# A change to a kernel

A Trainium2 kernel in raw Bass. Each change is traced through the code before it is run; then its result is given, and at the end why.

## The inputs

From the reference program:

~~~python
D_MODEL = 2048
BATCH = 1
SEQ = 256
DEPTH = 2
HEAD_DIM = 128
N_HEADS = D_MODEL // HEAD_DIM
H_DIFF = N_HEADS // 4
H_FOX = (N_HEADS - H_DIFF) // 2
H_DIL = N_HEADS - H_FOX - H_DIFF
DIFF_QK_DIM = HEAD_DIM // 2
DIFF_V_DIM = HEAD_DIM
DIL_PATTERNS = ((128, 1), (512, 4), (2048, 16))
Q_BLOCK = 128
NUM_BUCKETS = 32
MAX_DISTANCE = 2048
D_FF = 4 * D_MODEL
N_MOD = 6
RMS_EPS = 1e-6
FOX_QKV = 3 * H_FOX * HEAD_DIM
DIL_QKV = 3 * H_DIL * HEAD_DIM
DIFF_QK = 4 * H_DIFF * DIFF_QK_DIM
DIFF_V = H_DIFF * DIFF_V_DIM
P_IN = FOX_QKV + H_FOX + DIL_QKV + DIFF_QK + DIFF_V
SPLIT_IDX = [FOX_QKV, FOX_QKV + H_FOX, FOX_QKV + H_FOX + DIL_QKV, FOX_QKV + H_FOX + DIL_QKV + DIFF_QK]
kernel_name = "hybrid_fox_dilated_diff_adaln"
_drawn_inputs = setup_inputs
def setup_inputs(seed: int = 0) -> dict:
    key = jax.random.key(seed)
    ks = jax.random.split(key, 18)
    f32 = jnp.float32
    nrm = lambda k, shape, s: jax.random.normal(k, shape, f32) * s
    return {
        "x": nrm(ks[0], (BATCH, SEQ, D_MODEL), 1.0),
        "c": nrm(ks[1], (BATCH, D_MODEL), 1.0),
        "w_ada": nrm(ks[2], (DEPTH, D_MODEL, N_MOD * D_MODEL), 0.5 * D_MODEL ** -0.5),
        "b_ada": nrm(ks[3], (DEPTH, N_MOD * D_MODEL), 0.02),
        "norm1_g": 1.0 + nrm(ks[4], (DEPTH, D_MODEL), 0.05),
        "w_in": nrm(ks[5], (DEPTH, D_MODEL, P_IN), D_MODEL ** -0.5),
        "b_forget": 2.0 + nrm(ks[6], (DEPTH, H_FOX), 0.5),
        "lambda_q1": nrm(ks[7], (DEPTH, DIFF_QK_DIM), 0.1),
        "lambda_k1": nrm(ks[8], (DEPTH, DIFF_QK_DIM), 0.1),
        "lambda_q2": nrm(ks[9], (DEPTH, DIFF_QK_DIM), 0.1),
        "lambda_k2": nrm(ks[10], (DEPTH, DIFF_QK_DIM), 0.1),
        "diff_subln_g": 1.0 + nrm(ks[11], (DEPTH, DIFF_V_DIM), 0.05),
        "w_out": nrm(ks[12], (DEPTH, D_MODEL, D_MODEL), D_MODEL ** -0.5),
        "norm2_g": 1.0 + nrm(ks[13], (DEPTH, D_MODEL), 0.05),
        "w_mlp1": nrm(ks[14], (DEPTH, D_MODEL, D_FF), D_MODEL ** -0.5),
        "w_mlp2": nrm(ks[15], (DEPTH, D_FF, D_MODEL), D_FF ** -0.5),
        "rel_table": nrm(ks[16], (NUM_BUCKETS, H_DIL + H_DIFF), 0.5),
        "final_norm_g": 1.0 + nrm(ks[17], (D_MODEL,), 0.05),
    }
def setup_inputs(seed=0):
    import zlib
    import numpy as np
    out = dict(_drawn_inputs(seed))
    spreads = {}
    factors = {'lambda_q1': 3.587,
     'lambda_k1': 5.643,
     'lambda_q2': 8.0,
     'lambda_k2': 7.144,
     'diff_subln_g': 4.45}
    for name, (base, spread) in spreads.items():
        noise = np.random.default_rng([zlib.crc32(name.encode()), seed]).standard_normal(out[name].shape)
        drawn = base * np.exp(spread * noise) if base else spread * noise
        out[name] = __import__('jax').numpy.asarray(drawn.astype(out[name].dtype))
    for name, factor in factors.items():
        out[name] = (out[name] * factor).astype(out[name].dtype)
    return out
~~~

## The kernel

This version passes the check below. Parts that the changes do not touch are left out, as marked.

~~~python
from contextlib import ExitStack
import math
import numpy as np
import concourse.bass as bass
from concourse import mybir
F32 = mybir.dt.float32
F32R = mybir.dt.float32r
ALU = mybir.AluOpType
ACT = mybir.ActivationFunctionType
AX_X = mybir.AxisListType.X
P = 128
D = 2048
S = 256
DEPTH = 2
TB = S // P
KT = D // P
HD = 128
H_FOX, H_DIL, H_DIFF = 6, 6, 4
DQK = 64
D_FF = 4 * D
# ... lines 21 to 24 left out
NB = H_DIL + H_DIFF
# ... lines 26 to 28 left out
RING = 4
GROUPS = 48
FF0 = 16
PART = 1024
# ... lines 33 to 38 left out
NORM_BANKS = (4, 5, 2, 3, 6, 7, 4, 5)
B_T, B_Y, B_M = 4, 6, 7
TILES_0, TILES_1 = [1] * 8, [2] * 4 + [0] * 4
TILES_B = [[1] * 6 + [0] * 2, [1] * 6 + [0] * 2, [1] * 4 + [0] * 4]
TILES_11 = [1] * 6 + [0] * 2
TILES_OUT = [1] * 10 + [0] * 2 + [1] * 16 + [0] * 4
# ... lines 45 to 50 stand in the diff
             + [(j, k) for j in (2, 3) for k in range(CH)])
def lam_init(layer):
    return 0.8 - 0.6 * math.exp(-0.3 * layer)
def shape_constants():
    dist = np.arange(-(P - 1), 2 * P)
# ... lines 56 to 68 left out
    kinds = np.zeros((2, NB), np.float32)
# ... lines 70 to 77 left out
def trunk(nc, x, c, w_ada, b_ada, norm1_g, w_in, b_forget, lambda_q1, lambda_k1, lambda_q2, lambda_k2,
          diff_subln_g, w_out, norm2_g, w_mlp1, w_mlp2, rel_table, final_norm_g,
          hot, kinds, causal, tri, ident, flip, out):
    with ExitStack() as ctx:
# ... lines 82 to 84 left out
        def sem(name):
            return ctx.enter_context(nc.semaphore(name))
        x_res = sb("x_res", [P, TB, D])
# ... lines 88 to 90 left out
        ada_raw = sb("ada_raw", [P, 4, PART])
        ada_acc = sb("ada_acc", [P, 2, PART])
        w_raw = sb("w_raw", [P, RING, 2, N])
        w_hi, w_lo = sb("w_hi", [P, RING, 2, N], F32R), sb("w_lo", [P, RING, 2, N], F32R)
        area = sb("area", [P, 7168])
        bias = sb("bias", [P, NB, S])
        ident_sb, tri_sb = sb("ident_sb", [P, P]), sb("tri_sb", [P, P])
        causal_sb = sb("causal_sb", [P, S])
        ones, minus = sb("ones", [P, S]), sb("minus", [H_FOX, P])
        cols = sb("cols", [P, 80])
# ... lines 101 to 106 left out
        ssq, ssum, msq, rstd = sb("ssq", [P, TB, 2]), sb("ssum", [P, TB]), sb("msq", [P, TB]), sb("rstd", [P, TB])
# ... lines 108 to 112 left out
        ps = ctx.enter_context(nc.psum_tensor("ps", [P, 8, 512], F32))
        qkv = area[:, 0:3072].rearrange("p (g t n) -> p g t n", g=3, t=TB)
        q_t, k_t = area[:, 3072:3584], area[:, 3584:4096]
        z = area[:, 4096:5632].rearrange("p (m n) -> p m n", n=384)
        f_row = area[:, 5376:5632]
        f_one = area[:, 4864:5376].rearrange("p (a n) -> p a n", a=2)
        pair_bias = f_one
        p_t = area[:, 5632:6400].rearrange("p (a n) -> p a n", a=2)
        y32 = area[:, 6400:6912]
        fx, fa, fe, fl, fm, lf = (area[0:H_FOX, 3072 + S * n:3072 + S * (n + 1)] for n in range(6))
        u_tok = area[:, 4096:5120].rearrange("p (t n) -> p t n", t=TB)
        u32 = area[:, 5120:6144].rearrange("p (b n) -> p b n", b=2)
        gated = area[:, 0:1024].rearrange("p (t n) -> p t n", t=TB)
        squares = area[:, 1024:2560], area[:, 2560:3072]
        xn = area[:, 4096:6144].rearrange("p (b t n) -> p b t n", b=2, t=TB)
        h32 = area[:, 6144:7168].rearrange("p (b n) -> p b n", b=2)
        final_g = ada_acc[:, :, :].rearrange("p s n -> p (s n)")
# ... lines 130 to 135 stand in the diff
        lam_sb = area[:, 1024:1536].rearrange("p (a l d) -> p a l d", a=4, l=DEPTH)
        lam_junk = area[:, 1536:1792].rearrange("p (a d) -> p a d", a=4)
        w_landed = [sem(f"w_landed{s}") for s in range(RING)]
        w_rounded = sem("w_rounded")
        w_split = sem("w_split")
# ... lines 141 to 146 stand in the diff
        mod_out = sem("mod_out")
        out_act = sem("out_act")
        out_dve = sem("out_dve")
        gated_done = sem("gated_done")
        x_first = sem("x_first")
        sq_done = sem("sq_done")
        stat_sum, stat_ms, stat_rstd = sem("stat_sum"), sem("stat_ms"), sem("stat_rstd")
        gsc_done = sem("gsc_done")
        xn_done = sem("xn_done")
        xt_done = sem("xt_done")
        h_even, h_odd = sem("h_even"), sem("h_odd")
        h_rounded, h_split = sem("h_rounded"), sem("h_split")
        wf_landed, wf_rounded, wf_split = sem("wf_landed"), sem("wf_rounded"), sem("wf_split")
        f_logits, f_x, f_a, f_e, f_l, f_min, f_log = (sem(k) for k in (
            "f_logits", "f_x", "f_a", "f_e", "f_l", "f_min", "f_log"))
        f_turned, f_tok, f_sums, f_copied, f_masked = (sem(k) for k in (
            "f_turned", "f_tok", "f_sums", "f_copied", "f_masked"))
        qk_turned, qk_copied = sem("qk_turned"), sem("qk_copied")
        scored, z_done, exp_done, rden_done, rlam_done, first_scaled, p_done = (sem(k) for k in (
            "scored", "z_done", "exp_done", "rden_done", "rlam_done", "first_scaled", "p_done"))
        p_turned, p_copied, y_done, y_hi, y_lo = (sem(k) for k in ("p_turned", "p_copied", "y_done", "y_hi", "y_lo"))
        ysq_done, yms_done, yrs_done, yn_done, yn_turned, y32_done = (sem(k) for k in (
            "ysq_done", "yms_done", "yrs_done", "yn_done", "yn_turned", "y32_done"))
        relu_done, relu_turned, u32_done, u_rounded, u_split = (sem(k) for k in (
            "relu_done", "relu_turned", "u32_done", "u_rounded", "u_split"))
        s_const, s_rows, s_x, s_lam, s_small, s_fin = (sem(k) for k in (
            "s_const", "s_rows", "s_x", "s_lam", "s_small", "s_fin"))
        fill_done, rows_turned, cols_done = sem("fill_done"), sem("rows_turned"), sem("cols_done")
        bias_mm, dist_mm, dist_out, dist_saved, flipped_in, bias_out, lam_dot, lam_exp, lam_diff, lam_done = (sem(k) for k in (
            "bias_mm", "dist_mm", "dist_out", "dist_saved", "flipped_in", "bias_out", "lam_dot", "lam_exp", "lam_diff", "lam_done"))
        bias_taken, stood, stood_pool = sem("bias_taken"), sem("stood"), sem("stood_pool")
        y_final, s_out = sem("y_final"), sem("s_out")
        scratch = nc.dram_tensor("bias_by_distance", (NB, 383), F32).ap()
        blocks = bass.AP(tensor=scratch.tensor, offset=scratch.offset, ap=[[1, P], [383, NB], [1, S]])
        def tiles0(l):
            return START_TILES + l * (OWN_TILES + START_TILES)
        def chunk_no(l, g):
            return CH * (GROUPS * l + g)
        W_IN_GROUPS, GATED = 12, 20
        block = ctx.enter_context(nc.Block())
        @block.sync
        def _(sp):
            def load_chunk(q, s, sources):
                sp.wait_ge(w_split, q + 1)
# ... lines 191 to 197 stand in the diff
                for c in range(loaded, CH):
                    load_chunk(q + c, c % RING, sources(c))
                    counts, first, tile = before if c < 4 else tiles
                    at = c + 4 if c < 4 else c - 4
                    for n in range(first + sum(counts[:at]), first + sum(counts[:at + 1])):
# ... lines 203 to 210 left out
            def dil_kv(wi, i):
                return two(wi, COL_DIL + H_DIL * HD + S * i, COL_DIL + 2 * H_DIL * HD + S * i)
            none = ([0] * 8, 0, None)
            sp.dma_start(rows_sb[0:16, :], c.rearrange("b (k p) -> (b k) p", p=P)).then_inc(s_rows, 16)
            sp.dma_start(rows_sb[16:48, :], norm1_g.rearrange("l (k p) -> (l k) p", p=P)).then_inc(s_rows, 16)
# ... lines 216 to 222 stand in the diff
            sp.dma_start(flip_sb, flip).then_inc(s_const, 16)
            sp.dma_start(table_sb[0:NUM_BUCKETS, :], rel_table).then_inc(s_const, 16)
            sp.dma_start(table_sb[NUM_BUCKETS:NUM_BUCKETS + 2, :], kinds).then_inc(s_const, 16)
            for n, v in enumerate((lambda_q1, lambda_k1, lambda_q2, lambda_k2)):
                for l in range(DEPTH):
                    sp.dma_start(lam_sb[:, n, l, :], v[l:l + 1, :].to_broadcast([P, DQK])).then_inc(s_lam, 16)
            for l in range(DEPTH):
                sp.dma_start(sub_raw[:, l:l + 1], diff_subln_g[l].rearrange("(p a) -> p a", a=1)).then_inc(s_small, 16)
                sp.dma_start(bf[:, l:l + 1], b_forget[l].rearrange("(p a) -> p a", a=1)).then_inc(s_small, 16)
            for t in range(TB):
                sp.dma_start(x_res[:, t, :], x[0, t * P:(t + 1) * P, :]).then_inc(s_x, 16)
            for t in range(4, START_TILES):
# ... lines 235 to 241 stand in the diff
                if t == 16:
                    sp.wait_ge(dist_saved, 16)
                    sp.dma_start(flipped, blocks).then_inc(flipped_in, 16)
            for l in range(DEPTH):
                wi = w_in[l].rearrange("(k p) n -> p k n", p=P)
                wo = w_out[l].rearrange("(k p) n -> p k n", p=P)
# ... lines 248 to 253 stand in the diff
                def triple(i, qk, qv):
                    tile = lambda n: load_tile(l, t0 + 16 + 16 * i + n, n, 3 * D + PART * i)
                    q = chunk_no(l, 2) + 3 * CH * i
                    group(q, dil_kv(wi, i), none, (TILES_B[0], 0, tile))
                    group(q + CH, qk, (TILES_B[0], 0, tile), (TILES_B[1], 6, tile))
                    group(q + 2 * CH, qv, (TILES_B[1], 6, tile), (TILES_B[2], 12, tile))
                with sp.Fori(0, 2) as i:
                    triple(i, fox_qk(wi, i + 1), fox_v_dil_q(wi, i + 1))
                triple(2, two(wi, COL_DIFF, COL_DIFF + 512), two(wi, COL_DIFF + S, COL_DIFF + 1024))
                def tile_c(n):
                    load_tile(l, t0 + 64 + n, n % 16, (2 * D if n < 16 else 4 * D) + PART)
                group(chunk_no(l, 11), two(wi, COL_DIFF + 512 + S, COL_DIFF + 1024 + S), none, (TILES_11, 0, tile_c))
                tiles_c = TILES_11 + TILES_OUT
                for s, (j, k) in enumerate(OUT_ORDER):
                    load_chunk(chunk_no(l, 12) + s, s % RING, [(0, N, wo[:, 2 * k:2 * k + 2, N * j:N * j + N])])
                    for n in range(sum(tiles_c[:s + 4]), sum(tiles_c[:s + 5])):
                        tile_c(n)
                def quarter(f, before, counts, tile):
                    for j in range(8):
                        if j < 4:
                            src = lambda c: [(0, N, w1[:, 2 * c:2 * c + 2, bass.ds(D * f + N * j, N)])]
                        else:
                            src = lambda c: [(0, N, w2[:, bass.ds(KT * f + 2 * c, 2), N * (j - 4):N * (j - 3)])]
                        group(chunk_no(l, FF0) + 8 * CH * f + CH * j, src,
                              (counts[j - 1], sum(map(sum, counts[:j - 1])), tile) if j else before,
# ... lines 279 to 285 left out
            sp.wait_ge(mod_summed, PARTS)
            sp.dma_start(final_g, final_norm_g.rearrange("(a n) -> a n", a=1).to_broadcast([P, D])).then_inc(s_fin, 16)
            for n in range(4 * TB):
                t, j = n % TB, n // TB
                sp.wait_ge(y_final, n + 1)
                sp.dma_start(out[0, t * P:(t + 1) * P, N * j:N * j + N], x_res[:, t, N * j:N * j + N]).then_inc(s_out, 16)
            sp.wait_ge(s_out, 16 * 4 * TB)
        @block.gpsimd
        def _(pool):
            pool.sem_inc(w_split, RING)
            pool.sem_inc(w_used, RING)
            pool.sem_inc(a_done, 4)
            pool.sem_inc(u_split, 2)
            pool.sem_inc(y_lo, 1)
# ... lines 300 to 303 left out
            def start_part(n, slot, free, layer, col):
                if free is not None:
                    pool.wait_ge(mod_summed, free)
                    pool.sem_inc(stood_pool, 1)
                pool.memset(ada_acc[:, slot, :], 0.0).then_inc(acc_zeroed, 1)
                pool.wait_ge(acc_zeroed, n + 1)
                pool.dma_start(ada_acc[0:1, slot, :], b_ada[layer:layer + 1, bass.ds(col, PART)]).then_inc(acc_bias[slot], 16)
# ... lines 311 to 341 left out
        def _(act):
            def round_chunk(q, s, turn):
                act.wait_ge(w_landed[s], 32 * turn)
                act.wait_ge(w_used, q + 1)
                act.activation(w_hi[:, s], w_raw[:, s], ACT.Copy).then_inc(w_rounded, 1)
# ... lines 347 to 356 left out
            def mod_column(n, dst):
                act.wait_ge(mod_summed, n + 1)
                act.activation(dst, ps[:, B_M, 0:8], ACT.Copy).then_inc(mod_out, 1)
            def mod_row(n, col):
                act.wait_ge(mod_summed, n + 1)
                act.activation(gate[:, bass.ds(col, N)], ps[:, B_Y, :], ACT.Copy)
                act.activation(gate[:, bass.ds(col + N, N)], ps[:, B_M, :], ACT.Copy).then_inc(mod_out, 1)
            def qkv_out(l, g, slot, bank):
                act.wait_ge(w_used, RING + CH * GROUPS * l + CH * g + CH)
                act.activation(qkv[:, slot, 0, :], ps[:, bank, :], ACT.Copy)
                act.activation(qkv[:, slot, 1, :], ps[:, bank + 1, :], ACT.Copy).then_inc(out_act, 1)
            def qk_copy(pair, scale):
                act.wait_ge(qk_turned, pair + 1)
                act.activation(q_t, ps[:, B_T, :], ACT.Copy, scale=scale)
                act.activation(k_t, ps[:, B_T + 1, :], ACT.Copy).then_inc(qk_copied, 1)
            def exps(pair, maps):
                act.wait_ge(z_done, pair + 1)
                for m in range(maps):
                    for b in range(TB):
                        r = z[:, m, P * b:P + 2 * P * b]
                        last = act.activation(r, r, ACT.Exp, scale=-1.0, bias=low[:, 2 * m + b:2 * m + b + 1],
                                              accum_out=den[:, 2 * m + b:2 * m + b + 1])
                last.then_inc(exp_done, 1)
            def p_copy(pair):
                act.wait_ge(p_turned, pair + 1)
                act.activation(p_t[:, 0, :], ps[:, B_T, 0:384], ACT.Copy)
                act.activation(p_t[:, 1, :], ps[:, B_T + 1, 0:384], ACT.Copy).then_inc(p_copied, 1)
# ... lines 384 to 387 left out
            def y_squares(pair):
                act.wait_ge(y_done, pair + 1)
                for m in range(4):
                    last = act.activation(y32[:, m * P:(m + 1) * P], ps[:, B_Y, m * P:(m + 1) * P], ACT.Square,
                                          accum_out=yss[:, m:m + 1])
                last.then_inc(ysq_done, 1)
            def y_gain(l, n, k):
                act.wait_ge(yn_turned, n + 1)
                act.activation(y32, ps[:, B_M, :], ACT.Copy, scale=sub_col[:, l:l + 1]).then_inc(y32_done, 1)
                act.wait_ge(y32_done, n + 1)
                act.activation(u_hi[:, k:k + 2, :], y32.rearrange("p (a n) -> p a n", a=2), ACT.Copy).then_inc(y_hi, 1)
            def squares_ahead(n, groups):
                act.wait_ge(out_dve, groups)
                for t in range(TB):
                    if t:
                        act.wait_ge(sq_done, 4 * n + 1)
                    act.activation(squares[0], x_res[:, t, 0:3 * N], ACT.Square, accum_out=ssq[:, t, 0:1]).then_inc(sq_done, 1)
            def squares_rest(n, firsts, groups):
                for t in range(TB):
# ... lines 407 to 410 left out
                    act.wait_ge(sq_done, 4 * n + 2 + t)
                    act.activation(squares[1], x_res[:, t, 3 * N:D], ACT.Square, accum_out=ssq[:, t, 1:2]).then_inc(sq_done, 1)
            def build_h(n):
                act.wait_ge(gsc_done, n + 1)
                for u in range(8):
                    if u % 2 == 0:
# ... lines 417 to 419 left out
                        for a in range(2):
                            k = 2 * u + a
                            last = act.activation(h32[:, 0, a * S:(a + 1) * S], ps[:, NORM_BANKS[u], a * S:(a + 1) * S],
                                                  ACT.Identity, scale=gsc[:, k:k + 1], bias=mods[:, n % 2, 0, k:k + 1])
# ... lines 424 to 427 left out
                    act.activation(h_hi[:, 2 * u:2 * u + 2, :], h32[:, u % 2, :].rearrange("p (a n) -> p a n", a=2),
                                   ACT.Copy).then_inc(h_rounded, 1)
            act.wait_ge(rows_turned, 1)
            act.activation(cols[:], ps[:, B_T, 0:80], ACT.Copy).then_inc(cols_done, 1)
            act.wait_ge(lam_dot, 1)
# ... lines 433 to 448 stand in the diff
                mod_column(n, mods[:, 0, n // 2, 8 * (n % 2):8 * (n % 2) + 8])
            for l in range(DEPTH):
                n0, pair0, last_layer = tiles0(l) // 16, PAIRS * l, l == DEPTH - 1
                if l:
                    squares_ahead(2 * l, GATED * l - 1)
                    squares_rest(2 * l, GATED * l, GATED * l)
                build_h(2 * l)
                def round_forget():
                    act.wait_ge(wf_landed, 16 * (l + 1))
                    act.activation(wf_hi[:], wf_raw[:], ACT.Copy).then_inc(wf_rounded, 1)
                def log_forget():
# ... lines 460 to 464 left out
                    act.activation(fl, fe, ACT.Ln, bias=1.0).then_inc(f_l, 1)
                group(l, 0, {0: round_forget, 7: log_forget}, lambda: qkv_out(l, 0, 0, PAIR_A))
                def forget_tokens():
                    act.wait_ge(f_turned, l + 1)
                    act.activation(lf_tok[:].rearrange("p t h -> p (t h)"), ps[:, B_M, 0:TB * H_FOX], ACT.Copy).then_inc(f_tok, 1)
                def forget_copy():
                    act.wait_ge(f_sums, l + 1)
                    act.activation(f_row[0:H_FOX, :], ps[0:H_FOX, B_M, 0:S], ACT.Copy).then_inc(f_copied, 1)
# ... lines 473 to 498 left out
                def quarter(first, i):
                    f = i + (4 * l + first)
                    for j in range(8):
                        def squared():
                            for b in range(2):
# ... lines 504 to 506 left out
                                act.activation(u32[:, b, :], ps[:, B_T + b, :], ACT.Square).then_inc(u32_done, 1)
                                act.wait_ge(u32_done, u + 1)
                                k = 4 * (j - 1) + 2 * b
                                act.activation(u_hi[:, k:k + 2, :], u32[:, b, :].rearrange("p (a n) -> p a n", a=2),
                                               ACT.Copy).then_inc(u_rounded, 1)
                        def relu():
                            act.wait_ge(w_used, 8 * CH * i + (RING + chunk_no(l, FF0) + 8 * CH * first + CH * (j + 1)))
# ... lines 514 to 517 left out
                        if j in (3, 6) and first == 0:
                            side[1 if j == 6 else 2] = lambda: mod_row(n0 + 5 + j // 3, PART * (j // 6))
# ... lines 520 to 523 left out
                        group(l, 8 * i + (FF0 + 8 * first + j), side, relu if j < 4 else lambda: None,
                              last=last_layer and first == 2 and j == 7 and isinstance(i, int) and i == 1)
# ... lines 526 to 532 left out
                        quarter(2, i)
            squares_ahead(2 * DEPTH, GATED * DEPTH - 1)
            squares_rest(2 * DEPTH, GATED * DEPTH, GATED * DEPTH)
        @block.vector
        def _(dve):
# ... lines 538 to 548 stand in the diff
                for n in range(4 if last else CH):
                    if n == 7:
                        take_out()
                    split_chunk(CH * GROUPS * l + CH * g + (n + 4), n % RING)
                    for m in range(sum(counts[:n]), sum(counts[:n + 1])):
# ... lines 554 to 558 left out
            def logits(pair, kind, heads, maps):
                dve.wait_ge(scored, pair + 1)
                dve.sem_inc(stood, 1)
                for m in range(maps):
                    head = m % 2
                    for b in range(TB):
                        cols_ = slice(P * b, P + 2 * P * b)
                        add = (causal_sb[:, (1 - b) * P:S] if kind == "fox" else
                               pair_bias[:, head, (1 - b) * P:S] if kind == "dil" else bias[:, heads + head, (1 - b) * P:S])
# ... lines 568 to 580 left out
            def diff_weights(l, pair, n):
# ... lines 582 to 592 left out
                for m in range(2):
                    for b in range(TB):
                        at = slice(P * b, P + 2 * P * b)
                        last = dve.scalar_tensor_tensor(out=z[:, m, at], in0=z[:, 2 + m, at],
# ... lines 597 to 615 left out
            def add_gated(d, used, bank, col):
                dve.wait_ge(w_used, RING + used)
# ... lines 618 to 626 left out
            def norm_stats(n):
                dve.wait_ge(sq_done, 4 * n + 4)
                dve.tensor_tensor(ssum[:], ssq[:, :, 0], ssq[:, :, 1], ALU.add).then_inc(stat_sum, 1)
                dve.wait_ge(stat_sum, n + 1)
                dve.tensor_scalar(msq[:], ssum[:], 1.0 / D, EPS, ALU.mult, ALU.add).then_inc(stat_ms, 1)
# ... lines 632 to 640 left out
            def gain_scale(n, parts):
                dve.wait_ge(mod_out, parts)
# ... lines 643 to 661 left out
            def norm(n, parts):
                gain_scale(n, parts)
# ... lines 664 to 677 left out
            dve.wait_ge(s_small, 16 * 2 * DEPTH)
            for l in range(DEPTH):
                dve.tensor_scalar(neglam[:, l:l + 1], lam_d[:, l:l + 1], -lam_init(l), None, ALU.add)
                dve.tensor_scalar(sub_col[:, l:l + 1], sub_raw[:, l:l + 1], 1.0 - lam_init(l), None, ALU.mult)\
                   .then_inc(lam_done, 1)
# ... lines 683 to 696 stand in the diff
                nothing = lambda: None
                if l:
                    norm(2 * l, n0)
                else:
                    gain_scale(0, n0)
# ... lines 702 to 708 left out
                def forget_logits():
                    dve.wait_ge(f_logits, l + 1)
                    dve.tensor_scalar(fx, ps[0:H_FOX, B_M, 0:S], bf[:, l:l + 1], None, ALU.add).then_inc(f_x, 1)
# ... lines 712 to 717 left out
                tile_a = lambda m: sum_tile(t0, m, 0, in0 + 1)
                group(l, 0, TILES_0, tile_a, {0: split_forget, 7: lambda: (forget_logits(), forget_logs())}, nothing)
                group(l, 1, TILES_1, lambda m: tile_a(8 + m), {}, nothing)
                with dve.Fori(0, 3) as i:
                    def tile_b(first):
                        return lambda m: sum_tile(16 * i + (t0 + 16), first + m, 1, i + (in1 + 1))
# ... lines 724 to 729 left out
                    def take_bias():
                        dve.tensor_copy(pair_bias, bias[:, bass.ds(2 * i, 2), :]).then_inc(bias_taken, 1)
# ... lines 732 to 755 left out
                for s in range(32):
                    if s == 14:
                        dve.wait_ge(mod_out, n0 + 1)
# ... lines 759 to 761 left out
                    if s == 24:
                        dve.wait_ge(mod_out, n0 + 5)
# ... lines 764 to 772 left out
                def quarter(f0, i):
                    f = i + (4 * l + f0)
                    for j in range(8):
# ... lines 776 to 781 left out
                        def add_up():
                            if j in (4, 6) and f0 == 0:
                                dve.wait_ge(mod_out, n0 + 5 + j // 2)
# ... lines 785 to 791 left out
                        elif f0 == 2 and not last_layer:
                            counts = TILES_NEXT
                            slot, k0 = j // 4, 4 * (j % 4)
# ... lines 795 to 812 left out
            for n in range(4 * TB):
                t, j = n % TB, n // TB
                dve.scalar_tensor_tensor(out=x_res[:, t, N * j:N * j + N], in0=x_res[:, t, N * j:N * j + N],
# ... lines 816 to 818 left out
        def _(pe):
            def multiply(q, s, k, hi, lo, bank, first, last):
                pe.wait_ge(w_split, RING + q + 1)
                for a in range(2):
                    for t in range(TB):
# ... lines 824 to 827 left out
                        mm = pe.matmul(o, x_hi, w_lo[:, s, a, :], start=False, stop=last and a == 1)
                mm.then_inc(w_used, 1)
            def group(q, hi, lo, bank, side={}, ahead={}):
                for c in range(CH):
                    if c in ahead:
                        ahead[c]()
                    multiply(q + c, c % RING, c, hi, lo, bank, c == 0, c == CH - 1)
# ... lines 835 to 848 stand in the diff
            def turn_piece(n, s, parts):
                pe.wait_ge(xn_done, 4 * n + s + 1)
                if s == 2:
                    pe.wait_ge(mod_out, parts)
                if s == 3:
                    pe.wait_ge(h_even, 4 * n + 1)
                    pe.wait_ge(h_odd, 4 * n + 1)
                for u in range(2):
                    for a in range(2):
                        for t in range(TB):
                            col = (2 * u + a) * P
                            mm = pe.transpose(ps[:, NORM_BANKS[2 * s + u], a * S + t * P:a * S + (t + 1) * P],
                                              xn[:, s % 2, t, col:col + P], ident_sb[:])
                    mm.then_inc(xt_done, 1)
            def need_h(n):
                return {c: (lambda c=c: pe.wait_ge(h_split, 8 * n + c + 1)) for c in range(CH)}
            def turn_qk(pair, outs, q, k):
                pe.wait_ge(out_act, outs)
                for b, (slot, col) in enumerate((q, k)):
                    for a in range(2):
                        for t in range(TB):
                            mm = pe.transpose(ps[:, B_T + b, a * S + t * P:a * S + (t + 1) * P],
                                              qkv[:, slot, t, col + a * HD:col + (a + 1) * HD], ident_sb[:])
                mm.then_inc(qk_turned, 1)
            def score(pair, kind, parts, fox_pairs=None):
                pe.wait_ge(qk_copied, pair + 1)
                pe.wait_ge(y_lo, pair + 1)
                pe.wait_ge(mod_out, parts)
                if kind == "fox":
                    pe.wait_ge(f_masked, fox_pairs)
                for a in range(2):
                    for b in range(TB):
                        keys = P * (b + 1)
                        o = ps[:, B_Y + a, P * b:P * b + keys]
                        mm = pe.matmul(o, q_t[:, a * S + b * P:a * S + (b + 1) * P], k_t[:, a * S:a * S + keys],
                                       start=True, stop=kind != "fox")
                        if kind == "fox":
                            pe.matmul(o, f_one[0:H_FOX, a, b * P:(b + 1) * P], ones[0:H_FOX, 0:keys], start=False, stop=False)
                            mm = pe.matmul(o, minus[:, :], f_one[0:H_FOX, a, 0:keys], start=False, stop=True)
                mm.then_inc(scored, 1)
            def score_diff(pair, parts):
                pe.wait_ge(qk_copied, pair + 1)
                pe.wait_ge(y_lo, pair + 1)
                pe.wait_ge(mod_out, parts)
                for a in range(2):
                    for m in range(2):
                        r = slice(DQK * m, DQK * (m + 1))
                        for b in range(TB):
                            keys = P * (b + 1)
                            mm = pe.matmul(ps[:, B_T + 2 * a + m, P * b:P * b + keys],
                                           q_t[r, a * S + b * P:a * S + (b + 1) * P], k_t[r, a * S:a * S + keys],
                                           start=True, stop=True)
                mm.then_inc(scored, 1)
            def turn_p(pair):
                pe.wait_ge(p_done, pair + 1)
                for a in range(2):
                    for n in range(3):
                        mm = pe.transpose(ps[:, B_T + a, n * P:(n + 1) * P], z[:, a, n * P:(n + 1) * P], ident_sb[:])
                mm.then_inc(p_turned, 1)
            def mix(pair, slot, col):
                pe.wait_ge(p_copied, pair + 1)
                for a in range(2):
                    v = [qkv[:, slot, t, col + a * HD:col + (a + 1) * HD] for t in range(TB)]
                    pe.matmul(ps[:, B_Y, a * S:(a + 1) * S], v[0], p_t[:, a, 0:S], start=True, stop=False)
                    mm = pe.matmul(ps[:, B_Y, a * S + P:(a + 1) * S], v[1], p_t[:, a, S:384], start=False, stop=True)
                mm.then_inc(y_done, 1)
            def mix_diff(pair, slot, col):
                pe.wait_ge(p_copied, pair + 1)
                for a in range(2):
                    v = [qkv[:, slot, t, col + a * HD:col + (a + 1) * HD] for t in range(TB)]
# ... lines 919 to 921 left out
                    mm = pe.matmul(o[1], p_t[:, a, 2 * P:3 * P], v[1], start=False, stop=True)
                mm.then_inc(y_done, 1)
            def turn_y(n):
                pe.wait_ge(yn_done, n + 1)
                for m in range(4):
                    mm = pe.transpose(ps[:, B_M, m * P:(m + 1) * P], y32[:, m * P:(m + 1) * P], ident_sb[:])
                mm.then_inc(yn_turned, 1)
            pe.wait_ge(s_rows, 64)
# ... lines 930 to 947 stand in the diff
                for s in range(0 if l else 2, 4):
                    turn_piece(2 * l, s, n0)
                group(chunk_no(l, 0), h_hi, h_lo, PAIR_A, ahead=need_h(2 * l))
                pe.wait_ge(wf_split, l + 1)
                pe.wait_ge(mod_out, n0)
                o = ps[0:H_FOX, B_M, 0:S]
                for k in range(KT):
                    pe.matmul(o, wf_hi[:, k, :], h_hi[:, k, :], start=k == 0, stop=False)
                    pe.matmul(o, wf_hi[:, k, :], h_lo[:, k, :], start=False, stop=False)
                    mm = pe.matmul(o, wf_lo[:, k, :], h_hi[:, k, :], start=False, stop=k == KT - 1)
                mm.then_inc(f_logits, 1)
                def turn_forget():
                    pe.wait_ge(f_log, l + 1)
                    for t in range(TB):
                        mm = pe.transpose(ps[:, B_M, t * H_FOX:(t + 1) * H_FOX], lf[:, t * P:(t + 1) * P],
                                          ident_sb[0:H_FOX, 0:H_FOX])
                    mm.then_inc(f_turned, 1)
                def cumulate():
                    pe.wait_ge(f_tok, l + 1)
                    o = ps[0:H_FOX, B_M, :]
                    pe.matmul(o[:, 0:P], lf_tok[:, 0, :], tri_sb[:], start=True, stop=True)
                    pe.matmul(o[:, P:S], lf_tok[:, 0, :], ones[:, 0:P], start=True, stop=False)
# ... lines 970 to 974 left out
                with pe.Fori(0, 3) as i:
                    q, pf, pd = 3 * CH * i + chunk_no(l, 2), 2 * i + pair0, 2 * i + (pair0 + 1)
                    parts = i + (n0 + 1)
# ... lines 978 to 1014 left out
                def quarter(first, i):
                    f = i + (4 * l + first)
                    before = 4 * i + (GATED * l + 4 + 4 * first)
                    for j in range(8):
                        def turn_hidden():
# ... lines 1020 to 1023 left out
                            for b in range(2):
                                for a in range(2):
                                    for t in range(TB):
                                        col = (2 * b + a) * P
                                        mm = pe.transpose(ps[:, B_T + b, a * S + t * P:a * S + (t + 1) * P],
                                                          u_tok[:, t, col:col + P], ident_sb[:])
                                mm.then_inc(relu_turned, 1)
                        ahead, side = need_h(2 * l + 1) if j == 0 and first == 0 else {}, {}
                        if j in (0, 1):
                            pe.wait_ge(out_dve, before + j - 1)
                        if j in (6, 7):
                            pe.wait_ge(out_dve, before + j - 5)
# ... lines 1036 to 1064 left out
~~~

## The check

Each version is built for the chip and then run in the instruction-level simulator with its race detector on. The run must end, and the outputs must be finite and agree with the reference within bounds. A version can fail by a data race, a semaphore race, a deadlock, NaN or inf, wrong values, a read of memory that it has not written, or a refusal by the build. The simulator fills memory that was never written with NaN and refuses most reads of bytes that still belong to an earlier tile.

## Change 1, to the kernel above

~~~diff
--- before.py
+++ after.py
@@ -45,6 +45,7 @@
 TILES_GATE2 = [[1] * 6 + [0] * 2, [1] * 5 + [0] * 3, [1] * 5 + [0] * 3] * 2 + [[0] * 8] * 2
 TILES_NEXT = [1] * 4 + [0] * 4
 START_TILES = 64
+DIRECT = START_TILES // 4
 OWN_TILES = 128
 PARTS = (START_TILES + OWN_TILES) // 16 * DEPTH
 OUT_ORDER = ([(j, k) for j in (0, 1) for k in range(6)] + [(j, k) for j in (0, 1) for k in (6, 7)]
@@ -130,6 +131,7 @@
         hot_sb = area[0:34, 0:383]
         by_dist = area[0:NB, 1792:2175]
         flip_sb = area[:, 640 + 16:640 + 16 + P]
+        squares_start = area[:, 2176:2176 + D]
         flipped = area[:, 4096 + 512:4096 + 512 + NB * S].rearrange("p (h j) -> p h j", h=NB)
         rows_sb = area[0:80, 512:640]
         table_sb = area[0:34, 640:650]
@@ -141,6 +143,7 @@
         w_used = sem("w_used")
         a_landed = [sem(f"a_landed{s}") for s in range(4)]
         a_done = sem("a_done")
+        a_direct = sem("a_direct")
         acc_zeroed = sem("acc_zeroed")
         acc_bias = [sem(f"acc_bias{s}") for s in range(2)]
         mod_summed = sem("mod_summed")
@@ -191,7 +194,8 @@
                 for lo, width, src in sources:
                     sp.dma_start(w_raw[:, s, :, lo:lo + width], src).then_inc(w_landed[s], 32 // len(sources))
             def load_tile(layer, t, k, col):
-                sp.wait_ge(a_done, t + 1)
+                if t is not None:
+                    sp.wait_ge(a_done, t - DIRECT + 1)
                 sp.dma_start(ada_raw[:, k % 4, :], w_ada[layer, k * P:(k + 1) * P, bass.ds(col, PART)])\
                   .then_inc(a_landed[k % 4], 16)
             def group(q, sources, before, tiles, loaded=0):
@@ -216,7 +220,7 @@
             sp.dma_start(rows_sb[48:80, :], norm2_g.rearrange("l (k p) -> (l k) p", p=P)).then_inc(s_rows, 16)
             sp.dma_start(ident_sb[:], ident).then_inc(s_rows, 16)
             for t in range(4):
-                load_tile(0, t, t, 0)
+                load_tile(0, None, t, 0)
             sp.dma_start(tri_sb[:], tri).then_inc(s_const, 16)
             sp.dma_start(causal_sb[:], causal).then_inc(s_const, 16)
             sp.dma_start(hot_sb, hot).then_inc(s_const, 16)
@@ -235,7 +239,11 @@
                 if t == 48:
                     for s in range(RING):
                         load_chunk(s, s, fox_qk(w_in[0].rearrange("(k p) n -> p k n", p=P), 0)(s))
-                load_tile(0, t, t % 16, t // 16 * PART)
+                if t % 4 == 3:
+                    sp.wait_ge(a_direct, t // 4)
+                else:
+                    sp.wait_ge(a_done, 4 + 3 * (t // 4 - 1) + t % 4 + 1)
+                load_tile(0, None, t % 16, t // 16 * PART)
                 if t == 8:
                     sp.wait_ge(dist_out, 1)
                     sp.dma_start(scratch, by_dist).then_inc(dist_saved, 16)
@@ -248,6 +256,8 @@
                 w1 = w_mlp1[l].rearrange("(k p) n -> p k n", p=P)
                 w2 = w_mlp2[l].rearrange("(k p) n -> p k n", p=P)
                 t0 = tiles0(l)
+                if l == 0:
+                    sp.wait_ge(a_direct, DIRECT)
                 tile_a = lambda n: load_tile(l, t0 + n, n, 2 * D)
                 group(chunk_no(l, 0), fox_qk(wi, 0), none, (TILES_0, 0, tile_a), loaded=0 if l else RING)
                 group(chunk_no(l, 1), fox_v_dil_q(wi, 0), (TILES_0, 0, tile_a), (TILES_1, 8, tile_a))
@@ -433,16 +443,18 @@
             act.activation(lam_e[:], lam_s[:], ACT.Exp).then_inc(lam_exp, 1)
             act.wait_ge(dist_mm, 1)
             act.activation(by_dist, ps[0:NB, 0, 0:383], ACT.Copy).then_inc(dist_out, 1)
-            for h in range(0, NB, 2):
-                act.wait_ge(bias_mm, h // 2 + 1)
-                act.activation(bias[:, h:h + 2, :], ps[:, h // 2 % 4, :].rearrange("p (a n) -> p a n", a=2), ACT.Copy)\
-                   .then_inc(bias_out, 1)
             act.wait_ge(s_x, 32)
             act.wait_ge(fill_done, 1)
             for t in range(TB):
-                act.activation(area[:, D * (t + 1):D * (t + 2)], x_res[:, t, :], ACT.Square, accum_out=ssq[:, t, 0:1])\
-                   .then_inc(sq_done, 2)
+                if t:
+                    act.wait_ge(sq_done, 2)
+                act.activation(squares_start, x_res[:, t, :], ACT.Square, accum_out=ssq[:, t, 0:1]).then_inc(sq_done, 2)
             for n in range(4):
+                if n == 1:
+                    for h in range(0, NB, 2):
+                        act.wait_ge(bias_mm, h // 2 + 1)
+                        act.activation(bias[:, h:h + 2, :], ps[:, h // 2 % 4, :].rearrange("p (a n) -> p a n", a=2), ACT.Copy)\
+                           .then_inc(bias_out, 1)
                 if n == 3:
                     for s in range(RING):
                         round_chunk(s, s, 1)
@@ -538,11 +550,11 @@
             def split_chunk(q, s):
                 dve.wait_ge(w_rounded, q + 1)
                 dve.tensor_tensor(w_lo[:, s], w_raw[:, s], w_hi[:, s].bitcast(F32), ALU.subtract).then_inc(w_split, 1)
-            def sum_tile(t, k, slot, parts):
+            def sum_tile(t, k, slot, parts, before=None):
                 dve.wait_ge(a_landed[k % 4], 4 * t + 16 * (k // 4 + 1))
                 if k == 0:
                     dve.wait_ge(acc_bias[slot], 16 * parts)
-                dve.wait_ge(a_done, t + k + 4)
+                dve.wait_ge(a_done, 4 + (t + k - DIRECT if before is None else before))
                 dve.scalar_tensor_tensor(out=ada_acc[:, slot, :], in0=ada_raw[:, k % 4, :], scalar=cols[:, k:k + 1],
                                          in1=ada_acc[:, slot, :], op0=ALU.mult, op1=ALU.add).then_inc(a_done, 1)
             def group(l, g, counts, tile, side, take_out, last=False):
@@ -683,14 +695,15 @@
             dve.wait_ge(cols_done, 1)
             for t in range(START_TILES):
                 n = t // 16
-                sum_tile(16 * n, t % 16, n % 2, n // 2 + 1)
+                if t % 4 < 3:
+                    sum_tile(16 * n, t % 16, n % 2, n // 2 + 1, 3 * (t // 4) + t % 4)
                 if t == 24:
                     norm_stats(0)
                 if t == 32:
                     scale_piece(0, 0)
                     scale_piece(0, 1)
-                if t in range(54, 54 + RING):
-                    split_chunk(t - 54, t - 54)
+                if t >= START_TILES - 2 * RING and t % 2:
+                    split_chunk((t - 56) // 2, (t - 56) // 2)
             for l in range(DEPTH):
                 t0, n0, pair0, last_layer = tiles0(l), tiles0(l) // 16, PAIRS * l, l == DEPTH - 1
                 in0, in1 = 2 + 5 * l, 2 + 7 * l
@@ -835,14 +848,30 @@
                     if c in side:
                         side[c]()
             def sum_columns(n, slot):
-                pe.wait_ge(a_done, 16 * n + 20)
-                if not (isinstance(n, int) and n == 0):
-                    pe.wait_ge(mod_out, n)
+                pe.wait_ge(a_done, 16 * n + (20 - DIRECT))
+                pe.wait_ge(mod_out, n)
                 for m in range(8):
                     mm = pe.matmul(ps[:, B_M, m:m + 1], ada_acc[:, slot, m * P:(m + 1) * P], ones[:, 0:1], start=True, stop=True)
                 mm.then_inc(mod_summed, 1)
+            def start_columns(n, slot):
+                if n:
+                    pe.wait_ge(mod_out, n)
+                pe.matmul(ps[:, B_M, 0:8], causal_sb[0:1, 0:P], ones[0:1, 0:8], start=True, stop=False)
+                for k in (3, 7, 11, None, 15):
+                    if k is None:
+                        pe.wait_ge(a_done, 12 * n + 16)
+                    else:
+                        pe.wait_ge(a_landed[3], 16 * (4 * n + k // 4 + 1))
+                    for m in range(8):
+                        tile, by = ((ada_acc[:, slot, m * P:(m + 1) * P], ones[:, 0:1]) if k is None else
+                                    (ada_raw[:, 3, m * P:(m + 1) * P], cols[:, k:k + 1]))
+                        mm = pe.matmul(ps[:, B_M, m:m + 1], tile, by, start=False, stop=k == 15 and m == 7)
+                    if k is not None:
+                        mm.then_inc(a_direct, 1)
+                pe.wait_ge(a_direct, 4 * n + 4)
+                pe.sem_inc(mod_summed, 1)
             def sum_rows(n, slot):
-                pe.wait_ge(a_done, 16 * n + 20)
+                pe.wait_ge(a_done, 16 * n + (20 - DIRECT))
                 pe.wait_ge(mod_out, n)
                 pe.matmul(ps[:, B_Y, :], ones[:, 0:P], ada_acc[:, slot, 0:N], start=True, stop=True)
                 pe.matmul(ps[:, B_M, :], ones[:, 0:P], ada_acc[:, slot, N:2 * N], start=True, stop=True).then_inc(mod_summed, 1)
@@ -930,18 +959,20 @@
             pe.transpose(ps[:, B_T, 0:80], rows_sb, ident_sb[0:80, 0:80]).then_inc(rows_turned, 1)
             pe.wait_ge(s_const, 96)
             pe.matmul(ps[0:NB, 0, 0:383], table_sb, hot_sb, start=True, stop=True).then_inc(dist_mm, 1)
-            pe.wait_ge(flipped_in, 16)
-            for h in range(0, NB, 2):
-                if h // 2 >= 4:
-                    pe.wait_ge(bias_out, h // 2 - 3)
-                pe.matmul(ps[:, h // 2 % 4, :], flip_sb, flipped[:, h:h + 2, :], start=True, stop=True).then_inc(bias_mm, 1)
             pe.wait_ge(fill_done, 1)
+            pe.wait_ge(cols_done, 1)
             for n in range(4):
+                if n == 1:
+                    pe.wait_ge(flipped_in, 16)
+                    for h in range(0, NB, 2):
+                        if h // 2 >= 4:
+                            pe.wait_ge(bias_out, h // 2 - 3)
+                        pe.matmul(ps[:, h // 2 % 4, :], flip_sb, flipped[:, h:h + 2, :], start=True, stop=True).then_inc(bias_mm, 1)
                 if n == 3:
                     turn_piece(0, 0, 0)
                     pe.wait_ge(bias_out, NB // 2)
                     turn_piece(0, 1, 0)
-                sum_columns(n, n % 2)
+                start_columns(n, n % 2)
             for l in range(DEPTH):
                 n0, pair0 = tiles0(l) // 16, PAIRS * l
                 outs = W_IN_GROUPS * l
~~~

### Trace

1. The diff in order.
- `DIRECT = 64 // 4 = 16`.
- `squares_start` is area columns 2176:4224.
- New semaphore `a_direct`.
- `load_tile` waits `t - DIRECT + 1` or nothing; the first four loads pass `None`.
- The SP start loop gets its own waits on `a_direct` and `a_done`.
- SP waits `a_direct` 16 before layer 0's groups.
- ACT: the bias copies move to n == 1; the squares go to `squares_start`, in turn.
- DVE: `sum_tile` gains `before`; tiles with t % 4 == 3 are skipped at the start; the chunk splits move to t = 57, 59, 61, 63.
- PE: `sum_columns` and `sum_rows` waits fall by 16; new `start_columns` writes bank 7; the bias matmuls move to n == 1; a `cols_done` wait is added.

2. Start loads into slots 0-2. `sp.wait_ge(a_done, 4 + 3 * (t // 4 - 1) + t % 4 + 1)`: t=4 waits 5, t=16 waits 14, t=60 waits 47. DVE tile t has index 3*(t//4)+t%4: tile 0 is index 0 and brings `a_done` to 5, tile 12 is index 9 and brings it to 14, tile 56 is index 42 and brings it to 47. Each load therefore follows its slot's last reader. The initial 4 from Pool precedes every DVE increment, since DVE's first tile waits 4.

3. Slot 3. t=7 waits `a_direct` 1, set by the k=3 matmuls of n=0; t=51 waits 12, the k=15 group of n=2; t=63 waits 15, k=11 of n=3. PE waits `a_landed[3]` at `16 * (4 * n + k // 4 + 1)`: 16 for tile 3, 64 for tile 15, 256 for tile 63. One load per slot is in flight, so no count mixes two DMAs.

4. Hand-over to ordinary tiles. Is 49 enough for t=64, which overwrites tile 60 in slot 0? Tile 60 has index 45 and is finished only at `a_done` 50, so that wait alone is one short. But SP has first done `sp.wait_ge(a_direct, DIRECT)`. The sixteenth increment is on k=15 of n=3, after PE's `a_done` wait 12*3+16 = 52, so all 48 DVE tiles are done. At t=68 the wait is 53, exactly tile 64's completion. In general tile t-4 finishes at t-15, which is `t - DIRECT + 1`, in layer 1 too (t=256 waits 241).

5. DVE and PE counts after the start. `4 + (t + k - DIRECT)` at t=64, k=0 is 52, the total left by the start. `a_landed[3]` at t=64, k=3 is 256+16 = 272, the 17th load of that slot. `sum_rows(4)` waits 64+4 = 68 = 52+16. These agree.

6. Values in `start_columns`. The opener is `causal_sb[0:1, 0:P]` times `ones[0:1, 0:8]`, K=1. Does it add something nonzero? `logits` takes `causal_sb[:, (1 - b) * P:S]`, so for b=1 columns 0:128 face keys 0..127 of the first block, which every query of the second block may see: an additive 0. The array's construction is left out, but this use fixes it. PE waited `s_const` 96, six DMAs including `causal`, and `fill_done` for `ones`. The opener sets the written-bits of columns 0:8 on all 128 partitions, and later `start=False` matmuls add, as the Trainium skill's PSUM page states. No other write to bank 7 falls between. Direct tiles give sum over p of `ada_raw[p, m] * cols[p, k]`, the same product DVE formed; `None` adds the twelve tiles and the bias row. All sixteen tiles enter once.

7. End of each part. `pe.wait_ge(a_direct, 4 * n + 4)` precedes `pe.sem_inc(mod_summed, 1)`. A plain increment is no completion signal by itself, but the wait is on a matmul's own increment, and matmuls complete in program order per the Trainium skill's PSUM page. So ACT's read of bank 7 and Pool's reuse of the `ada_acc` slot are ordered. Part n+1 waits `mod_out` n+1 before its opener; no bank conflict.

8. Moved bias block. Previously the squares followed the bias copies, so `sq_done` 4 also kept DVE's `xn` writes (4096:6144) away from PE's reads of `flipped` (4608:7168). That order is gone. Can `scale_piece(0, 0)` at t=32 overwrite `flipped` early? DVE has just done `sum_tile` for tile 32, waiting `a_landed[0]` 128+16 = 144, the ninth load of slot 0. SP issues it after t=31, which waits `a_direct` 7, the k=11 matmuls of n=1. On PE those follow all five bias matmuls. The chain PE, SP, DMA, DVE orders the overwrite.

9. `squares_start`. It ends at 4224, `flipped` begins at 4608, and `by_dist` ends at 2175, so the DMA reads and writes there are clear. Its tail meets `xn` at 4096:4224; `norm_stats(0)` at t=24 waits `sq_done` 4 before DVE writes. The second square waits `sq_done` 2.

10. Other readers of `bias` and its banks. DVE's later reads of `bias` follow `split_chunk` waits on `w_rounded`, issued by ACT at n == 3, after the copies. `dist_mm` and the bias matmuls share bank 0; `flipped_in` follows `dist_saved`, which follows `dist_out`. `turn_piece(0, 1, 0)` in banks 2 and 3 still waits `bias_out` 5; banks 4 and 5 follow `cols_done`.

11. Deadlock. PE n=0 needs tiles to 15 and DVE to 14; SP's stop at t=8 needs `dist_out`, which ACT gives before any `mod_summed` wait. ACT then passes the squares, `mod_column(0)`, then the bias copies; PE's n=1 bias matmuls need ACT only there. `flipped` is issued right after t=16's load. `norm_stats(0)` on DVE at t=24 needs only the early squares. PE at n=3 needs `xn_done`, made at t=32. Chunk loads come at t=48; ACT rounds them after part 2, and DVE splits from t=57, with no need of part 3's end. SP at t=51 needs part 2, that is DVE to t=46. No cycle appears.

12. Legality. New matmuls are fp32 from SBUF into one bank, starting at partition 0; one more semaphore stays below the 256 on the core, of which some are reserved.

13. Weighing. The riskiest access is DVE's `xn` write over `flipped`, closed by tile 32's landing behind `a_direct` 7; next is t=64's short wait, closed by the `a_direct` 16 wait. No fault is left standing, so the forecast is a pass, with residual risk in the left-out lines.

Verdict before the run: it passes the check (chance of passing: 88 in 100).

### Result

The version passed the check.

## Why change 1 passed

A near version deadlocked:

~~~text
DeadlockException: Deadlock detected!
simulate(): machine quiescent with 30 timeline(s) still parked — deadlock:
  core 0 I-10717: parked on SemWait { wait: SyncWait { sync_type: semaphore, id: 186, ant_name: Some("flipped_in"), wait_mode: sem_ge_imm, wait_value: Some(16), wait_reg: None }, receive_overhead_ns: 29 }
  core 0 I-3826: parked on SemWait { wait: SyncWait { sync_type: semaphore, id: 116, ant_name: Some("mod_summed"), wait_mode: sem_ge_imm, wait_value: Some(1), wait_reg: None }, receive_overhead_ns: 8 }
[cut]
~~~

From that version to this one (the hunks that bear on the fault; 3 others are left out):

~~~diff
--- before.py
+++ after.py
@@ -443,14 +444,16 @@
             act.wait_ge(dist_mm, 1)
             act.activation(by_dist, ps[0:NB, 0, 0:383], ACT.Copy).then_inc(dist_out, 1)
-            for h in range(0, NB, 2):
-                act.wait_ge(bias_mm, h // 2 + 1)
-                act.activation(bias[:, h:h + 2, :], ps[:, h // 2 % 4, :].rearrange("p (a n) -> p a n", a=2), ACT.Copy)\
-                   .then_inc(bias_out, 1)
             act.wait_ge(s_x, 32)
             act.wait_ge(fill_done, 1)
             for t in range(TB):
-                act.activation(area[:, D * (t + 1):D * (t + 2)], x_res[:, t, :], ACT.Square, accum_out=ssq[:, t, 0:1])\
-                   .then_inc(sq_done, 2)
+                if t:
+                    act.wait_ge(sq_done, 2)
+                act.activation(squares_start, x_res[:, t, :], ACT.Square, accum_out=ssq[:, t, 0:1]).then_inc(sq_done, 2)
             for n in range(4):
+                if n == 1:
+                    for h in range(0, NB, 2):
+                        act.wait_ge(bias_mm, h // 2 + 1)
+                        act.activation(bias[:, h:h + 2, :], ps[:, h // 2 % 4, :].rearrange("p (a n) -> p a n", a=2), ACT.Copy)\
+                           .then_inc(bias_out, 1)
                 if n == 3:
                     for s in range(RING):
@@ -956,11 +960,13 @@
             pe.wait_ge(s_const, 96)
             pe.matmul(ps[0:NB, 0, 0:383], table_sb, hot_sb, start=True, stop=True).then_inc(dist_mm, 1)
-            pe.wait_ge(flipped_in, 16)
-            for h in range(0, NB, 2):
-                if h // 2 >= 4:
-                    pe.wait_ge(bias_out, h // 2 - 3)
-                pe.matmul(ps[:, h // 2 % 4, :], flip_sb, flipped[:, h:h + 2, :], start=True, stop=True).then_inc(bias_mm, 1)
             pe.wait_ge(fill_done, 1)
+            pe.wait_ge(cols_done, 1)
             for n in range(4):
+                if n == 1:
+                    pe.wait_ge(flipped_in, 16)
+                    for h in range(0, NB, 2):
+                        if h // 2 >= 4:
+                            pe.wait_ge(bias_out, h // 2 - 3)
+                        pe.matmul(ps[:, h // 2 % 4, :], flip_sb, flipped[:, h:h + 2, :], start=True, stop=True).then_inc(bias_mm, 1)
                 if n == 3:
                     turn_piece(0, 0, 0)
~~~

The easiest place to break is the order of SP and PE around `flipped`. SP issues that DMA only at `if t == 16`. Before that, its loads of slot 3 stop at `sp.wait_ge(a_direct, t // 4)`: at t=7 for 1, at t=11 for 2, at t=15 for 3. Only PE raises `a_direct`, inside `start_columns`.

This version holds because `pe.wait_ge(flipped_in, 16)` stands under `if n == 1`. PE runs `start_columns(0, 0)` first, brings `a_direct` to 4, and so lets SP pass t=15 and reach t=16.

In the near version the same wait and the bias matmuls stood before the loop. PE waited for `flipped_in`, SP waited at t=7 for `a_direct` 1, and neither could move. The message shows the wait on `flipped_in` 16; its instruction can only be PE's. I-3826, on `mod_summed` 1, is likely Pool waiting for a free `ada_acc` slot: ACT would have been parked earlier, on `bias_mm`, since its copies then preceded `mod_column`. SP's entry is in the cut part.

The rule comes from the code: each engine runs its stream in order, so a wait must not stand ahead of the increments that its own producer needs.

On a chip. No chip run of this version is shown, and a pass in the simulator leaves that open.

The trace in hindsight. The forecast was right. Step 11 decided it, with step 3: "t=7 waits `a_direct` 1, set by the k=3 matmuls of n=0", and `flipped` issued at t=16, awaited by PE only at n=1. The trace did not join these two into the cycle that the near version ran into, nor name t=15's wait for 3; its riskiest access was another one. Recounted: `a_done` 5, 14, 47, 52, 53, 68, 241, `a_landed` 144, 256, 272 and `a_direct` 7, 12, 15 all agree. Step 6's zero from `causal_sb` rests on a left-out construction; the passing values fit it. Steps 7, 8 and 11 lean on left-out bodies of `scale_piece` and Pool; the result settles those for the simulator.

To carry over. When a load loop gains a wait on an engine's progress, list, for each turn of that wait, every DMA issued behind it, and check that the engine waits for none of them before it makes the increment that this wait needs.
